# A change to a kernel

A Trainium2 kernel in raw Bass. Each change is traced through the code before it is run; then its result is given, and at the end why.

## The inputs

From the reference program:

~~~python
D_MODEL = 1024
BATCH = 1
SEQ = 512
DEPTH = 2
DEC_BATCH = 8
DEC_SEQ = 8
PAST_LEN = 2048
PAGE_SIZE = 128
HEAD_DIM = 64
N_MIXERS = 4
H_A = D_MODEL // (N_MIXERS * HEAD_DIM)
H_B = D_MODEL // (N_MIXERS * HEAD_DIM)
H_C = D_MODEL // (N_MIXERS * HEAD_DIM)
H_D = D_MODEL // (N_MIXERS * HEAD_DIM)
MIX_WIDTH = (H_A + H_B + H_C + H_D) * HEAD_DIM
DK_B = HEAD_DIM // 2
GLA_RANK = 16
GLA_TAU = 16.0
CHUNK = 64
Q_BLOCK = 128
ROPE_THETA = 500000.0
ROPE_DIMS = HEAD_DIM // 4
DILATIONS = ((128, 1), (512, 4), (2048, 16))
MAX_WINDOW = 2048
SB_BIAS_INIT = -6.0
D_FF = 2 * D_MODEL
EPS = 1e-6
PROJ_SIZES = (
    H_A * HEAD_DIM, H_A * HEAD_DIM, H_A * HEAD_DIM, H_A, H_A, H_A * HEAD_DIM,
    H_B * DK_B, H_B * DK_B, H_B * HEAD_DIM, H_B * HEAD_DIM, GLA_RANK,
    H_C * HEAD_DIM, H_C * HEAD_DIM, H_C * HEAD_DIM,
    H_D * HEAD_DIM, H_D * HEAD_DIM, H_D * HEAD_DIM,
)
N_IN = sum(PROJ_SIZES)
kernel_name = "hybrid_mlstm_gla_dilated_stickbreak_decoder_step"
~~~

The reference program's inputs, by name, type and shape:

~~~text
x_prompt: float32 [1, 512, 1024]
x_sample: float32 [8, 8, 1024]
cache_sb_k: float32 [2, 160, 128, 4, 64]
cache_sb_v: float32 [2, 160, 128, 4, 64]
page_table: int32 [8, 16]
cache_win_k: float32 [2, 8, 2048, 4, 64]
cache_win_v: float32 [2, 8, 2048, 4, 64]
state_mlstm_c: float32 [2, 8, 4, 64, 64]
state_mlstm_n: float32 [2, 8, 4, 64]
state_mlstm_m: float32 [2, 8, 4]
state_gla_s: float32 [2, 8, 4, 32, 64]
g_ffn1_pre: float32 [2, 1024]
w_ffn1_in: float32 [2, 1024, 4096]
w_ffn1_out: float32 [2, 2048, 1024]
g_ffn1_post: float32 [2, 1024]
g_mix_pre: float32 [2, 1024]
w_in: float32 [2, 1024, 3352]
b_ig: float32 [2, 4]
b_fg: float32 [2, 4]
g_head_a: float32 [2, 256]
w_gla_a2: float32 [2, 16, 128]
b_gla_a: float32 [2, 128]
g_head_b: float32 [2, 256]
b_sb: float32 [2, 4]
w_out: float32 [2, 1024, 1024]
g_mix_post: float32 [2, 1024]
g_ffn2_pre: float32 [2, 1024]
w_ffn2_in: float32 [2, 1024, 4096]
w_ffn2_out: float32 [2, 2048, 1024]
g_ffn2_post: float32 [2, 1024]
~~~

## The kernel

This version passes the check below. Parts that the changes do not touch are left out, as marked.

~~~python
from contextlib import ExitStack, contextmanager
import numpy as np
import concourse.bass as bass
from concourse import mybir
ALU = mybir.AluOpType
ACT = mybir.ActivationFunctionType
AX = mybir.AxisListType
F32 = mybir.dt.float32
I32 = mybir.dt.int32
F32R = mybir.dt.float32r
D_MODEL = 1024
SEQ = 512
DEPTH = 2
DEC_BATCH = 8
DEC_SEQ = 8
# ... lines 16 to 21 left out
DK_B = HD // 2
# ... lines 23 to 26 left out
EPS = 1e-6
ROPE_HALF = HD // 8
THETA = 500000.0
# ... lines 30 to 34 left out
NS = DEC_BATCH * DEC_SEQ
NT = SEQ + NS
PT_TILES = SEQ // P
TILES = PT_TILES + 1
ROWS = [P] * PT_TILES + [NS]
HALF = NT // 2
# ... lines 41 to 53 left out
PARTS = ((slice(0, P), slice(0, PT_TILES)), (slice(0, NS), slice(PT_TILES, TILES)))
def constants():
# ... lines 56 to 73 left out
    rs, rh, rq = p // (H * DEC_SEQ), p // DEC_SEQ % H, p % DEC_SEQ
# ... lines 75 to 93 left out
    first = (np.arange(NT) >= SEQ) & ((np.arange(NT) - SEQ) % DEC_SEQ == 0)
# ... lines 95 to 106 left out
    inv = np.float32(THETA) ** (-np.arange(ROPE_HALF, dtype=f) / np.float32(ROPE_HALF))
    pos = np.concatenate([np.arange(SEQ), PAST_LEN + np.arange(NS) % DEC_SEQ, np.zeros(P - NS)]).astype(f)
    ang = (pos[:, None] * inv[None, :].astype(f)).astype(f)
# ... lines 110 to 115 left out
        S = dict(**{s: st.enter_context(nc.semaphore(f"{name}_{s}")) for s in sems.split()})
# ... lines 117 to 145 left out
Y_SUM, X_SUM = 6, 7
LAST_BANK = X_SUM
# ... lines 148 to 152 left out
def half_of(half):
    return slice(half * HALF, (half + 1) * HALF)
# ... lines 155 to 168 left out
def load_project_first(sp, S, E, w_in, at, slot):
    w_v = w_in[bass.ds(at, 1)].rearrange("o (c p) f -> p (o c) f", p=P)
    (_, src, width), = BLOCKS[0][1]
    dst = E["w_raw"][:, slot].rearrange("p (c f) -> p c f", c=KC // 2)
    cs = slice(KC // 2 * slot, KC // 2 * (slot + 1))
# ... lines 174 to 180 stand in the diff
class Count:
    def __init__(self, tiles):
        self.tiles = tiles
    def at(self, f, half):
# ... lines 185 to 187 left out
def y_bank(E, units, q):
    return E["ps"][:, LAST_BANK if q == len(units) - 1 else q % 4, 0:HALF]
def y_adds(units, q):
    return sum(f > 0 for f, _ in units[:q])
def y_squares(act, E, S, F, units, q, fresh):
    f, half = units[q]
    if f == 0:
        dst = E["acc_y"][:, half_of(half)]
    else:
        dst = F["sq"][:, q % 2]
        if not fresh and q > 0 and y_adds(units, q - 1) > 0:
            act.wait_ge(S["y_added"], y_adds(units, q - 1))
    act.activation(dst, y_bank(E, units, q), ACT.Square).then_inc(S["y_squared"], 1)
    act.activation(E["Y"][:, f, half_of(half)], y_bank(E, units, q), ACT.Copy,
                   scale=E["gpost"][:, f:f + 1]).then_inc(S["y_gained"], 1)
def y_add(dve, E, S, F, units, q, fresh):
    f, half = units[q]
    if f > 0:
        acc = E["acc_y"][:, half_of(half)]
        dve.wait_ge(S["y_squared"], 1 if fresh else q + 1)
        if not fresh and y_adds(units, q) > 0:
            dve.wait_ge(S["y_added"], y_adds(units, q))
        dve.tensor_tensor(acc, acc, F["sq"][:, q % 2], ALU.add).then_inc(S["y_added"], 1)
def y_sum(pe, E, S, half, added):
    pe.wait_ge(S["y_added"], added)
    pe.matmul(E["ps"][:, Y_SUM, 0:HALF], E["mean"][:], E["acc_y"][:, half_of(half)], start=True, stop=True).then_inc(
        S["sum_done"], 1)
def y_rms_vector(dve, E, S, F, kind, half):
    if kind == "ffn":
# ... lines 217 to 232 stand in the diff
    for f, half in tiles:
        n, hs = N.at(f, half), half_of(half)
        if n >= 2:
            dve.wait_ge(S["x_new"], n - 1)
        dve.tensor_tensor(F["tmp"][:, n % 2], E["Y"][:, f, hs], E["inv_y"][:, hs], ALU.mult).then_inc(S["tmp_done"], 1)
        if low and (f, half) != tiles[0]:
            fin_low(dve, E, S, N, n - 1)
        dve.wait_ge(S["tmp_done"], n + 1)
        dve.tensor_tensor(E["X"][:, f, hs], E["X"][:, f, hs], F["tmp"][:, n % 2], ALU.add).then_inc(S["x_new"], 1)
    if low:
        fin_low(dve, E, S, N, n)
def fin_low(dve, E, S, N, n):
    f, half = N.tiles[n]
    hs = half_of(half)
    dve.wait_ge(S["h_hi"], n + 1)
    dve.scalar_tensor_tensor(E["h_lo"][:, f, hs], E["X"][:, f, hs], E["gpre"][:, f:f + 1],
                             E["h_hi"][:, f, hs].bitcast(F32), ALU.mult, ALU.subtract).then_inc(S["h_lo"], 1)
def fin_scalar(act, E, S, F, N, tiles):
    for f, half in tiles:
        n, hs = N.at(f, half), half_of(half)
        act.wait_ge(S["x_new"], n + 1)
        act.activation(E["h_hi"][:, f, hs], E["X"][:, f, hs], ACT.Copy, scale=E["gpre"][:, f:f + 1]).then_inc(S["h_hi"], 1)
        if f == 0:
            act.activation(E["acc_x"][:, hs], E["X"][:, f, hs], ACT.Square).then_inc(S["x_squared"], 1)
        else:
            if N.adds(n) >= 2:
                act.wait_ge(S["x_added"], N.adds(n) - 1)
            act.activation(F["xsq"][:, N.adds(n) % 2], E["X"][:, f, hs], ACT.Square).then_inc(S["x_squared"], 1)
def fin_gpsimd(pool, E, S, F, N, tiles):
    for f, half in tiles:
        if f > 0:
            n, hs = N.at(f, half), half_of(half)
            pool.wait_ge(S["x_squared"], n + 1)
            if N.adds(n) > 0:
# ... lines 267 to 286 stand in the diff
OPEN = Count(LATE_TILES + SECOND_TILES)
# ... lines 288 to 309 stand in the diff
        pe.wait_ge(So["h_lo"], OPEN.at(f, half) + 1)
def out_units(nk):
    if nk == FF:
        return [(f, half) for f in range(KC - 2) for half in range(2)] + [(f, half) for half in range(2)
# ... lines 314 to 316 left out
    return max(units.index((f, half)) for f in fs for half in range(2))
def first_half_end(units):
    return max(q for q, (f, half) in enumerate(units) if half == 0)
# ... lines 320 to 330 left out
def post_tensor(pe, E, S, St, a_hi, a_lo, nk, base, warm, operand):
    units = out_units(nk)
    width = SLOT // nk
    first = first_half_end(units)
    for q, (f, half) in enumerate(units):
        n, hs = base + f * P // width, half_of(half)
        pe.wait_ge(S["w_lo"], n + 1 - warm)
        if 4 <= q < len(units) - 1:
            pe.wait_ge(St["y_gained"], q - 3)
        hi, lo = (E[x][:, n % 2].rearrange("p (k n) -> p k n", k=nk) for x in ("w_hi", "w_lo"))
        cols = slice(f * P % width, f * P % width + P)
        for k in range(nk):
# ... lines 343 to 345 left out
            if q == first + 1 and k == 7 and nk > 8:
                y_sum(pe, E, St, 0, y_adds(units, first + 1))
        mm.then_inc(S["y_done"], 1)
        if q == first + 1 and nk == 8:
            y_sum(pe, E, St, 0, y_adds(units, first + 1))
# ... lines 351 to 355 left out
def chunks_after(units, nk, base, q):
    return [base + m + 2 for m in range(D_MODEL * nk // SLOT - 2)
            if out_last(units, [f for f in range(KC) if f * P * nk // SLOT == m]) == q]
def post_scalar(act, E, S, St, F, nk, base, warm, kind):
# ... lines 360 to 372 stand in the diff
        upto = AHEAD * (x + 1) // (len(rest) + 1)
        fin_scalar(act, E, St, F, TAIL, EARLY_TILES[done:upto])
        done = upto
        act.wait_ge(S["y_done"], q + 1)
        y_squares(act, E, St, F, units, q, False)
    fin_scalar(act, E, St, F, TAIL, EARLY_TILES[done:])
# ... lines 379 to 383 left out
def post_vector(dve, E, S, St, F, nk, base, warm, kind):
    units = out_units(nk)
    first = first_half_end(units)
    rest = range(first + 1, len(units) - 1)
    for q in range(first + 1):
        y_add(dve, E, St, F, units, q, False)
# ... lines 390 to 396 stand in the diff
        upto = AHEAD * (x + 1) // (len(rest) + 1)
        fin_vector(dve, E, St, F, TAIL, EARLY_TILES[done:upto])
        done = upto
        y_add(dve, E, St, F, units, q, False)
    fin_vector(dve, E, St, F, TAIL, EARLY_TILES[done:])
    split_lo(dve, S, E, 0, base + D_MODEL * nk // SLOT + 1 - warm)
STAGE_SEMS = (WEIGHT_SEMS + " ".join(f"open_{n}" for n in FIN_SEMS.split()) + " "
              + " ".join(f"tail_{n}" for n in FIN_SEMS.split()) + " y_done post_gain_loaded pre_gain_loaded ")
def opening(S):
    return {n: S["open_" + n] for n in FIN_SEMS.split()}
def ending(S):
    return {n: S["tail_" + n] for n in FIN_SEMS.split()}
# ... lines 409 to 418 left out
AQ, BQ, BK, CQ, DQ, AK, CK, DK = 0, 2, 3, 4, 6, 8, 8, 12
# ... lines 420 to 422 left out
QK_SCALE = HD ** -0.5
PAIR = (0, 2, 4, 2)
def ffn(nc, E, l, name, w_in, w_out, g_post, kind, g_next, at_next, load_next):
    sems = STAGE_SEMS + "unit_done scaled silu_done a_done a_hi a_lo"
    with stage(nc, name, sems) as (S, sb, block):
        So, St = opening(S), ending(S)
        F = fin_buffers(sb)
        a_hi = sb("a_hi", [P, FF, NT], F32R)
        a_lo = sb("a_lo", [P, FF, NT], F32R)
        gate = sb("gate", [P, 4, HALF])
        inv_x = sb("inv_x", [P, NT])
        @block.sync
        def _(sp):
# ... lines 436 to 438 left out
            sp.wait_ge(So["y_gained"], 1)
            sp.dma_start(E["gpost"][:], layer_cols(g_post, l), allow_slow_non_contiguous=True).then_inc(
                S["post_gain_loaded"], 16)
            sp.wait_ge(So["h_lo"], len(OPEN.tiles))
# ... lines 443 to 453 left out
        def _(pe):
            def unit(i, j, first):
                slot, half = j % 2, j // 2
                n, hs = 2 * i + slot, half_of(half)
                if not first:
# ... lines 459 to 465 left out
                for b in range(2):
                    for c in range(KC):
                        if first and b == 0 and j % 2 == 0:
                            open_operand(pe, So, c, half)
                        mm = split_products(pe, E["ps"][:, PAIR[j] + b, 0:HALF], hi[:, b, c], lo[:, b, c],
                                            E["h_hi"][:, c, hs], E["h_lo"][:, c, hs], c == 0, c == KC - 1)
                    if first and j == 0 and b == 0:
# ... lines 473 to 481 stand in the diff
                for j in range(4):
                    unit(i, j, False)
            def operand(q, k, half):
                if q < 2 and k == 0:
                    pe.wait_ge(S["a_lo"], 2 * FF - 2 + 2 * half)
            post_tensor(pe, E, S, St, a_hi, a_lo, FF, FF, 1, operand)
        def a_part(x, i, j):
            n = 2 * i + j % 2
            return x[:, bass.ds(n, 1), half_of(j // 2)].rearrange("p o n -> p (o n)")
# ... lines 491 to 493 left out
        def _(act):
# ... lines 495 to 497 left out
                act.wait_ge(S["a_done"], 4 * i + j + 1)
                act.activation(a_part(a_hi, i, j), gate[:, j, :], ACT.Copy).then_inc(S["a_hi"], 1)
            def split(i, slot):
# ... lines 501 to 510 stand in the diff
            split(0, 1)
            with act.Fori(1, FF // 2) as i:
                unit(i, 0)
# ... lines 514 to 518 left out
            post_scalar(act, E, S, St, F, FF, FF, 1, "ffn")
        @block.vector
        def _(dve):
            def unit(i, j):
                unit_wait(dve, i, j)
                dve.tensor_tensor(gate[:, j, :], E["ps"][:, PAIR[j], 0:HALF], inv_x[:, half_of(j // 2)],
                                  ALU.mult).then_inc(S["scaled"], 1)
                dve.wait_ge(S["silu_done"], 4 * i + j + 1)
                dve.tensor_tensor(gate[:, j, :], gate[:, j, :], E["ps"][:, PAIR[j] + 1, 0:HALF],
                                  ALU.mult).then_inc(S["a_done"], 1)
# ... lines 529 to 538 stand in the diff
            unit(0, 3)
            split_lo(dve, S, E, 1, 3)
            with dve.Fori(1, FF // 2) as i:
                unit(i, 0)
# ... lines 543 to 547 left out
            post_vector(dve, E, S, St, F, FF, FF, 1, "ffn")
        @block.gpsimd
        def _(pool):
            fin_gpsimd(pool, E, So, F, OPEN, LATE_TILES + SECOND_TILES)
            fin_gpsimd(pool, E, St, F, TAIL, EARLY_TILES)
def project(nc, E, M, l, w_in, kind):
    sems = (WEIGHT_SEMS + " ".join(f"open_{n}" for n in FIN_SEMS.split())
            + " unit_done act_out dve_out ones_set spilled col_sums col_rms col_inv")
# ... lines 556 to 558 left out
    with stage(nc, "pr", sems) as (S, sb, block):
        So = opening(S)
        F = fin_buffers(sb)
        inv_x = sb("inv_x", [P, NT])
        inv_col = sb("inv_col", [P, 2, TILES])
        rms_col = sb("rms_col", [P, TILES])
# ... lines 565 to 583 left out
        def _(sp):
            for b, (kind_, parts) in enumerate(BLOCKS):
                if b == 0:
                    continue
                if b == 4:
                    sp.wait_ge(So["x_new"], len(OPEN.tiles))
# ... lines 590 to 611 left out
        def _(pool):
            fin_gpsimd(pool, E, So, F, OPEN, LATE_TILES + SECOND_TILES)
            pool.wait_ge(So["x_added"], OPEN_ADDS[1])
# ... lines 615 to 620 left out
        def _(pe):
# ... lines 622 to 627 left out
            def products(u, hc, first):
                b, kind_, m, half = units[u]
                hi, lo = (E[x][:, hc].rearrange("p (c f) -> p c f", c=KH) for x in ("w_hi", "w_lo"))
                hs = half_of(half)
                for c in range(KH):
                    cc = KH * hc + c
                    if first:
                        open_operand(pe, So, cc, half)
                    if kind_ == "rows":
                        out = E["ps"][:ROWS[m], u % BANKS, 0:512]
                        ops = (E["h_hi"][:, cc, tok(m)], E["h_lo"][:, cc, tok(m)], hi[:, c, :], lo[:, c, :])
                    else:
# ... lines 640 to 642 left out
                        out = E["ps"][:cols.stop - cols.start, u % BANKS, 0:HALF]
                        ops = (hi[:, c, cols], lo[:, c, cols], E["h_hi"][:, cc, hs], E["h_lo"][:, cc, hs])
                    mm = split_products(pe, out, *ops, cc == 0, cc == KC - 1)
                return mm
            for b, mine in enumerate(numbers):
                groups = (mine[:4], mine[4:]) if len(mine) > BANKS else (mine,)
                for g, group in enumerate(groups):
                    for hc in range(2):
# ... lines 651 to 653 left out
                        for u in group:
# ... lines 655 to 657 left out
                            if u == mine[-1]:
                                mm.then_inc(S["chunk_done"], 1)
                            elif hc == 1:
                                mm.then_inc(S["unit_done"], 1)
# ... lines 662 to 668 stand in the diff
                                       stop=True, skip_group_check=True)
                    mm.then_inc(S["col_sums"], 1)
        def unit_wait(eng, u):
            b = units[u][0]
# ... lines 673 to 676 left out
        def copies(u):
            b, kind_, m, half = units[u]
            hs = half_of(half)
            bank = E["ps"][:, u % BANKS, :]
            if kind_ == "turned":
                tile = tiles_of[b][m]
                scale = {AK: QK_SCALE, AK + 2: QK_SCALE, BQ: DK_B ** -0.5, DQ: QK_SCALE, DQ + 1: QK_SCALE}.get(tile, 1.0)
                if tile >= KC:
                    return [(slice(0, HD), M["TR"][0:HD, tile, hs], bank[0:HD, 0:HALF], scale),
                            (slice(HD, P), M["TR"][HD:P, tile + 1, hs], bank[HD:P, 0:HALF], scale)]
                return [(slice(0, P), M["TR"][:, tile, hs], bank[:, 0:HALF], scale)]
            if kind_ == "gates":
                return [(slice(0, GATE_ROWS), M["gates"][:, hs], bank[:GATE_ROWS, 0:HALF], 1.0)]
# ... lines 690 to 698 left out
        def column(m, scale):
            return inv_col[0:ROWS[m], 0 if scale == 1.0 else 1, m:m + 1]
        @block.scalar
        def _(act):
            def split(n):
# ... lines 704 to 719 stand in the diff
                        unit_wait(act, u)
                        if b >= 5:
                            act.wait_ge(S["spilled"], 16)
                        for _rs, out, src, scale in copies(u):
                            ins = act.activation(out, src, ACT.Copy, scale=column(units[u][2], scale))
# ... lines 725 to 728 left out
        def _(dve):
            def evict(u):
# ... lines 731 to 733 left out
                    dve.wait_ge(S["spilled"], 16)
                for rs, out, src, scale in copies(u):
                    if kind_ == "rows":
                        ins = dve.tensor_scalar(out, src, column(m, scale), None, ALU.mult)
# ... lines 738 to 744 stand in the diff
                mine = [u for u in numbers[b] if u in by_dve]
                if len(numbers[b]) > BANKS:
                    for u in mine[:4]:
# ... lines 748 to 761 stand in the diff
                            S["col_inv"], 1)
                    dve.wait_ge(S["col_inv"], 4)
                for u in mine:
                    evict(u)
# ... lines 766 to 793 left out
def paced(first, last, weights):
    total, plan, seen = sum(weights), [], 0
    for w in weights:
        seen += w
        plan.append(first + round((last - first) * seen / total))
    return plan
def rotary(nc, E, M, l, O, C, side, plan):
    with stage(nc, "ro", "consts dve_step turned_q turned_k act_out dve_out rotated") as (S, sb, block):
# ... lines 802 to 812 left out
        def vector_program(dve):
            step = stepper(dve, S["dve_step"])
            dve.wait_ge(S["consts"], 32)
            for rs, ts in PARTS:
# ... lines 817 to 828 left out
            for rs, ts in PARTS:
# ... lines 830 to 842 left out
        def scalar_program(act):
            yield
            yield
            for n in range(2 * TILES):
                t, pair = n // 2, n % 2
                act.wait_ge(S["turned_q"], n + 1)
                act.activation(M["CQT"][:, pair, tok(t)], E["ps"][:, n % 2, 0:ROWS[t]], ACT.Copy,
                               scale=QK_SCALE).then_inc(S["act_out"], 1)
# ... lines 851 to 886 left out
def head_vector(dve, S, B, h, gate):
    n = len(PARTS)
    for rs, ts in PARTS:
        dve.tensor_tensor(B["sq"][rs, ts], h[rs, ts], h[rs, ts], ALU.mult).then_inc(S["squared"], 1)
    dve.wait_ge(S["squared"], n)
    for rs, ts in PARTS:
        dve.tensor_reduce(B["ssq"][rs, ts, :], B["sq"][rs, ts].rearrange("p t (h d) -> p t h d", h=H), AX.X,
                          ALU.add).then_inc(S["ssq_done"], 1)
    yield
    dve.wait_ge(S["root_done"], n)
    for rs, ts in PARTS:
        dve.reciprocal(B["ssq"][rs, ts, :], B["ssq"][rs, ts, :]).then_inc(S["root_inv_done"], 1)
    dve.wait_ge(S["root_inv_done"], n)
    for rs, ts in PARTS:
# ... lines 901 to 904 left out
    for rs, ts in PARTS:
# ... lines 906 to 908 left out
def head_scalar(act, E, M, S, B, chunk, bank):
    act.wait_ge(S["ssq_done"], len(PARTS))
    for rs, ts in PARTS:
        act.activation(B["ssq"][rs, ts, :], B["ssq"][rs, ts, :], ACT.Sqrt, bias=E["eps"][rs, 0:1],
                       scale=1.0 / HD).then_inc(S["root_done"], 1)
# ... lines 914 to 921 left out
def head_tensor(pe, E, S, h, bank):
    yield
    yield
    pe.wait_ge(S["head_gated"], len(PARTS))
# ... lines 926 to 935 left out
def mlstm(nc, E, M, l, I, O, C, side, plan):
    sems = HEAD_SEMS + ("consts state bias gains dve_step cleared pe_step dve_to_act act_to_dve dve_to_pe "
# ... lines 938 to 941 left out
    with stage(nc, "ml", sems) as (S, sb, block):
# ... lines 943 to 977 left out
        ps = E["ps"]
        AUX, QB, BC, SC, OUT, PS, SS, NB = 3, 2, 0, 1, (2, 3), 2, (0, 1), 0
        first = SEQ
# ... lines 981 to 989 left out
        def sync_program(sp):
            sp.dma_start(b_i[:], layer_col(I["b_ig"], l)).then_inc(S["bias"], 16)
            sp.dma_start(b_f[GATE_F:GATE_F + H, :], layer_col(I["b_fg"], l)).then_inc(S["bias"], 16)
            with nc.allow_non_contiguous_dma(reason="32 stabilisers"):
                sp.dma_start(m0[:], I["state_mlstm_m"][bass.ds(l, 1)].rearrange("o r h -> h (o r)")).then_inc(S["bias"], 16)
# ... lines 995 to 1039 left out
        def vector_program(dve):
# ... lines 1041 to 1044 left out
            dve.wait_ge(S["bias"], 48)
            step(dve.tensor_scalar(ig[:], M["gates"][GATE_I:GATE_I + H, :], b_i[:, 0:1], None, ALU.add))
            dve.tensor_scalar(fy[:], M["gates"][GATE_F:GATE_F + H, :], b_f[GATE_F:GATE_F + H, 0:1], None,
                              ALU.add).then_inc(S["dve_to_act"], 1)
# ... lines 1049 to 1066 left out
            dve.tensor_tensor(ea[:].rearrange("p (r t) -> p r t", t=DEC_SEQ), s_rows(a),
                              m0[:].unsqueeze(2).to_broadcast([H, DEC_BATCH, DEC_SEQ]), ALU.add).then_inc(S["dve_to_act"], 1)
# ... lines 1069 to 1111 left out
            for h in range(H):
# ... lines 1113 to 1117 left out
                dve.tensor_tensor(c0[:, :, h, :], c0[:, :, h, :],
                                  ps[:, SS[h % 2], 0:4 * (HD + 1)].rearrange("p (q e) -> p q e", q=4), ALU.add).then_inc(S["s_state_added"], 1)
# ... lines 1120 to 1139 left out
        def scalar_program(act):
# ... lines 1141 to 1145 left out
            act.activation(sp_[:], sp_[:], ACT.Exp, scale=-1.0).then_inc(S["act_to_dve"], 1)
            act.wait_ge(S["act_to_dve"], 2)
            act.activation(sp_[:], sp_[:], ACT.Ln, bias=1.0).then_inc(S["act_to_dve"], 1)
# ... lines 1149 to 1151 left out
            act.activation(ws[:], ws[:], ACT.Exp).then_inc(S["exps_done"], 1)
            act.activation(em[:], m[:], ACT.Exp, scale=-1.0).then_inc(S["exps_done"], 1)
            act.activation(ea[:], ea[:], ACT.Exp).then_inc(S["exps_done"], 1)
# ... lines 1155 to 1159 left out
            for u, (h, c) in enumerate(units):
# ... lines 1161 to 1164 left out
                act.activation(ex[:r, u % 2, 0:w], ps[:r, BC, 0:w], ACT.Exp,
                               bias=cols[:r, 0, c, h:h + 1]).then_inc(S["weights_done"], 1)
# ... lines 1167 to 1296 left out
def gla(nc, E, M, l, I, O, C, side, plan):
# ... lines 1298 to 1302 left out
    with stage(nc, "gl", sems) as (S, sb, block):
# ... lines 1304 to 1322 left out
        bias = sb("bias", [P, 1])
# ... lines 1324 to 1327 left out
        ps = E["ps"]
# ... lines 1329 to 1333 left out
        def sync_program(sp):
            sp.dma_start(w2[:], I["w_gla_a2"][bass.ds(l, 1)].rearrange("o r n -> (o r) n")).then_inc(S["params"], 16)
            sp.dma_start(bias[:], layer_col(I["b_gla_a"], l)).then_inc(S["params"], 16)
# ... lines 1337 to 1365 left out
        def vector_program(dve):
# ... lines 1367 to 1373 left out
            for half in range(2):
                dve.tensor_scalar(y[:, half * HALF:(half + 1) * HALF], ps[:, PRE[half], 0:HALF], bias[:, 0:1], None,
                                  ALU.add).then_inc(S["y_ready"], 1)
# ... lines 1377 to 1409 left out
            for t, r in enumerate(ROWS):
# ... lines 1411 to 1420 left out
                if t < PT_TILES:
                    dve.wait_ge(S["update_done"], 2 * t + 2)
                    for j in range(2):
                        c = 2 * t + j
                        step(dve.tensor_tensor(upd[:], ps[:, UPD, j * W4:(j + 1) * W4], head_cols[:], ALU.mult))
                        dve.scalar_tensor_tensor(state[:, c + 1, :], state[:, c, :], whole[:, c:c + 1], upd[:],
                                                 ALU.mult, ALU.add).then_inc(S["state_new"], 1)
# ... lines 1428 to 1434 left out
            for s in range(DEC_BATCH):
                dve.wait_ge(S["s_update_done"], s + 1)
                step(dve.tensor_tensor(upd[:], ps[:, S_UPD[s % 2], 0:W4], head_cols[:], ALU.mult))
                dve.scalar_tensor_tensor(s_state[:, s, :], s_state[:, s, :], whole[:, NCH + s:NCH + s + 1], upd[:],
                                         ALU.mult, ALU.add).then_inc(S["s_state_new"], 1)
# ... lines 1440 to 1450 left out
        def scalar_program(act):
# ... lines 1452 to 1458 left out
            act.activation(sp_[:], sp_[:], ACT.Exp, scale=-1.0).then_inc(S["act_to_dve"], 1)
            act.wait_ge(S["act_to_dve"], 2)
            act.activation(sp_[:], sp_[:], ACT.Ln, bias=1.0).then_inc(S["act_to_dve"], 1)
# ... lines 1462 to 1464 left out
            act.activation(y[:], bsum[:], ACT.Exp).then_inc(S["exps_done"], 1)
            act.activation(e1[:], mid[:], ACT.Exp).then_inc(S["exps_done"], 1)
            act.wait_ge(S["exps_done"], 2)
            act.activation(mid[:], mid[:], ACT.Exp, scale=-1.0).then_inc(S["exps_done"], 1)
            act.activation(rest[:], rest[:], ACT.Exp).then_inc(S["exps_done"], 1)
            act.activation(whole[:], whole[:], ACT.Exp).then_inc(S["exps_done"], 1)
# ... lines 1471 to 1572 left out
    for u, (i, h, kind) in enumerate(PROMPT_UNITS):
# ... lines 1574 to 1582 left out
        for i, kind in final_at.get(t, ()):
# ... lines 1584 to 1590 left out
def prompt_attention(nc, E, M, l, I, O, C, side, plan):
    sems = ("consts scores_done z_ready negated row_ready abs_done exp_done ln_done f_done sum_done scanned a_ready "
# ... lines 1593 to 1599 left out
    earlier = {u: G["turned_units"][x - 2] if x >= 2 else None for x, u in enumerate(G["turned_units"])}
    final_no = {(k[1], k[2]): x for x, k in enumerate(G["finals"])}
    with stage(nc, "pa", sems) as (S, sb, block):
        ps = E["ps"]
        win_mask = sb("win_mask", [P, SEQ])
        strict = sb("strict", [P, P])
        bias = sb("bias", [P, H])
# ... lines 1607 to 1611 left out
        inv = sb("inv", [P, PT_TILES, H])
# ... lines 1613 to 1621 left out
        def sync_program(sp):
            sp.dma_start(win_mask[:], C["win_mask"]).then_inc(S["consts"], 16)
            sp.dma_start(strict[:], C["strict_mask"]).then_inc(S["consts"], 16)
            sp.dma_start(bias[:], layer_row(I["b_sb"], l)).then_inc(S["consts"], 16)
# ... lines 1626 to 1678 left out
        def vector_program(dve):
# ... lines 1680 to 1682 left out
            for t in range(G["ticks"]):
                u = t - 2
                if 0 <= u < len(units) and units[u][2] == "stick":
# ... lines 1686 to 1688 left out
                    dve.scalar_tensor_tensor(fu, zu, 0.0, fu, ALU.max, ALU.add).then_inc(S["f_done"], 1)
                    dve.wait_ge(S["f_done"], s + 1)
                    dve.tensor_tensor_scan(fu[:, ::-1], one[:, 0:1].to_broadcast([P, w]), fu[:, ::-1], 0.0,
                                           ALU.mult, ALU.add).then_inc(S["sum_done"], 1)
                    dve.wait_ge(S["sum_done"], s + 1)
                    dve.tensor_tensor(zu, zu, fu, ALU.subtract).then_inc(S["scanned"], 1)
                if t < len(units):
# ... lines 1696 to 1701 left out
                    if kind == "window":
                        dve.tensor_tensor_reduce(zt, score_bank(t), win_mask[:, SEQ - w:SEQ], op0=ALU.add, op1=ALU.min,
                                                 scale=-1.0, scalar=3e38, accum_out=mx[:, i, h:h + 1]
                                                 ).then_inc(S["z_ready"], 1)
                    else:
                        if i > 0:
                            dve.tensor_scalar(zt[:, 0:w - P], score_bank(t)[:, 0:w - P], bias[:, h:h + 1], None, ALU.add)
                        dve.scalar_tensor_tensor(zt[:, w - P:w], score_bank(t)[:, w - P:w], bias[:, h:h + 1], strict[:],
                                                 ALU.add, ALU.add).then_inc(S["z_ready"], 1)
                for u in G["out_at"].get(t, ()):
                    i, h, kind = units[u]
                    if h == H - 1:
                        x = final_no[i, kind]
                        if kind == "window":
                            dve.wait_ge(S["row_ready"], nth[u] + 1)
                            dve.reciprocal(inv[:, i], total[:, i]).then_inc(S["inverse"], 1)
# ... lines 1718 to 1729 left out
        def scalar_program(act):
            act.preload_act_table_set("natural_log_exp_and_others")
            for t in range(G["ticks"]):
                u = t - 2
                if 0 <= u < len(units) and units[u][2] == "stick":
                    zu = z[:, u % PZ, 0:width(u)]
                    act.wait_ge(S["scanned"], nth[u] + 1)
                    act.activation(zu, zu, ACT.Exp).then_inc(S["a_ready"], 1)
# ... lines 1738 to 1750 left out
                if t < len(units):
# ... lines 1752 to 1758 left out
                    else:
# ... lines 1760 to 1764 left out
                        act.activation(fu, fu, ACT.Exp, scale=-1.0).then_inc(S["exp_done"], 1)
                        act.wait_ge(S["exp_done"], s + 1)
                        act.activation(fu, fu, ACT.Ln, bias=1.0).then_inc(S["ln_done"], 1)
# ... lines 1768 to 1793 left out
def side_plan():
    passes, units, chunks = [], [], []
    nth = {"stick": 0, "window": 0}
    for p, (kind, g) in enumerate(SIDE_ORDER):
# ... lines 1798 to 1801 left out
        first, unit0 = len(chunks), len(units)
# ... lines 1803 to 1814 left out
        passes.append(dict(kind=kind, window=window, g=g, unit0=unit0, end=end, chunk0=first, chunks=len(groups),
                           row=nth["window"] if window else None))
# ... lines 1817 to 1867 left out
def sample_attention(nc, st, E, M, l, I, C):
    ps = E["ps"]
# ... lines 1870 to 1886 left out
    S = {s: st.enter_context(nc.semaphore(f"sa_{s}")) for s in sems.split()}
# ... lines 1888 to 2042 left out
    def value_unit(pe, m, n):
# ... lines 2044 to 2046 left out
        first = c["first"] and (n is None or n == c["unit0"])
# ... lines 2048 to 2107 left out
    def scalar_tick(act, t):
# ... lines 2109 to 2114 left out
        for c in weighed_at(t, 1):
            act.wait_ge(S["scanned"], c["stick"] + 1)
            act.activation(z_of(c), z_of(c), ACT.Exp).then_inc(S["a_ready"], 1)
        for c in weighed_at(t, 0):
# ... lines 2119 to 2124 left out
            act.activation(f_of(c), f_of(c), ACT.Exp, scale=-1.0).then_inc(S["exp_done"], 1)
            act.wait_ge(S["exp_done"], s + 1)
            act.activation(f_of(c), f_of(c), ACT.Ln, bias=1.0).then_inc(S["ln_done"], 1)
# ... lines 2128 to 2181 left out
    def vector_tick(dve, t):
# ... lines 2183 to 2194 left out
        for c in weighed_at(t, 1):
            s, w = c["stick"], c["width"]
            dve.wait_ge(S["ln_done"], s + 1)
            dve.scalar_tensor_tensor(f_of(c), z_of(c), 0.0, f_of(c), ALU.max, ALU.add).then_inc(S["f_done"], 1)
            dve.wait_ge(S["f_done"], s + 1)
            carried = 0.0 if c["first"] else f[:, (s - 1) % Z_SLOTS, 0:1]
            dve.tensor_tensor_scan(f_of(c)[:, ::-1], one[:, 0:1].to_broadcast([P, w]), f_of(c)[:, ::-1], carried,
                                   ALU.mult, ALU.add).then_inc(S["sum_done"], 1)
            dve.wait_ge(S["sum_done"], s + 1)
# ... lines 2204 to 2216 left out
        if t in G["ends"]:
# ... lines 2218 to 2220 left out
            if q["window"]:
                dve.wait_ge(S["row_ready"], q["row"] + 1)
                dve.reciprocal(total[:, q["g"]:q["g"] + 1], total[:, q["g"]:q["g"] + 1]).then_inc(S["inv_done"], 1)
                dve.wait_ge(S["inv_done"], q["row"] + 1)
# ... lines 2225 to 2232 left out
    return dict(S=S, zw=zw, ticks=G["ticks"], done=dict(sync=0, gpsimd=0, tensor=0, scalar=0, vector=0),
                keys=[landed(False, U - SLOTS + x) for x in range(SLOTS)], sync=sync_tick, gpsimd=gpsimd_tick, tensor=tensor_tick, scalar=scalar_tick, vector=vector_tick)
def finish_pages(nc, E, keys):
    with stage(nc, "se", "pages_moved") as (S, _sb, block):
# ... lines 2237 to 2243 left out
        def _(dve):
            dve.tensor_scalar(E["pages"][:], E["pages"][:], N_POOL, None, ALU.add).then_inc(S["pages_moved"], 1)
            dve.tensor_scalar(E["page_rows"][:], E["page_rows"][:], N_POOL * PAGE // SG, None, ALU.add).then_inc(S["pages_moved"], 1)
            dve.wait_ge(S["pages_moved"], 2)
def output(nc, E, M, l, I, g_next, load_next):
    with stage(nc, "ou", STAGE_SEMS + "mix_hi mix_lo x_loaded") as (S, sb, block):
        St = ending(S)
        F = fin_buffers(sb)
# ... lines 2252 to 2272 left out
        def _(act):
            for half in range(2):
                for c in range(KC):
                    act.activation(hi[:, c, half_of(half)], M["mixT"][:, c, half_of(half)], ACT.Copy).then_inc(S["mix_hi"], 1)
# ... lines 2277 to 2280 left out
        def _(dve):
            for half in range(2):
                for c in range(KC):
                    dve.wait_ge(S["mix_hi"], KC * half + c + 1)
                    dve.tensor_tensor(lo[:, c, half_of(half)], M["mixT"][:, c, half_of(half)],
                                      hi[:, c, half_of(half)].bitcast(F32), ALU.subtract).then_inc(S["mix_lo"], 1)
# ... lines 2287 to 2321 left out
def beginning(nc, E, I, C):
    sems = (WEIGHT_SEMS + " ".join(f"tail_{n}" for n in FIN_SEMS.split())
            + " loaded ident_loaded x0 x1 x2 x3 x4 cleared y_cleared rows_loaded widened turned act_out dve_out pre_gain_loaded")
    with stage(nc, "start", sems) as (S, sb, block):
        St = ending(S)
        F = fin_buffers(sb)
# ... lines 2328 to 2353 left out
        def _(pool):
            pool.memset(E["Y"][:], 0.0).then_inc(S["y_cleared"], 1)
            pool.memset(E["acc_y"], 0.0).then_inc(S["y_cleared"], 1)
            pool.memset(E["ev"], 1.0).then_inc(S["y_cleared"], 1)
            pool.memset(E["inv_y"], 1.0).then_inc(S["y_cleared"], 1)
            fin_gpsimd(pool, E, St, F, TAIL, EARLY_TILES)
# ... lines 2360 to 2375 left out
        def _(act):
# ... lines 2377 to 2381 left out
            fin_scalar(act, E, St, F, TAIL, EARLY_TILES)
# ... lines 2383 to 2386 left out
        def _(dve):
            dve.memset(E["ps"][:, LAST_BANK, :], 0.0)
            dve.memset(E["eps"][:], EPS)
# ... lines 2390 to 2399 left out
            fin_vector(dve, E, St, F, TAIL, EARLY_TILES)
# ... lines 2401 to 2404 left out
            dve.tensor_scalar(E["page_rows"][:], wide[:], PAGE // SG, lane[:, 0:1], ALU.mult, ALU.add)
def ending_stage(nc, E, O):
    sems = " ".join(f"open_{n}" for n in FIN_SEMS.split()) + " turned act_out dve_out stored"
    with stage(nc, "end", sems) as (S, sb, block):
        So = opening(S)
        F = fin_buffers(sb)
# ... lines 2411 to 2415 left out
        def _(pe):
            y_sum(pe, E, So, 1, 1)
            for t, r in enumerate(ROWS):
                pe.wait_ge(So["x_new"], len(LATE_TILES) if (t + 1) * P <= HALF else len(OPEN.tiles))
                for half in range(2):
                    if t >= 2:
                        pe.wait_ge(S["act_out"] if half == 0 else S["dve_out"], t - 1)
                    for c in range(4):
                        mm = pe.transpose(E["ps"][:r, 2 * (t % 2) + half, c * P:(c + 1) * P],
                                          E["X"][:, 4 * half + c, tok(t)], E["ident"][:])
# ... lines 2426 to 2433 stand in the diff
                act.activation(dst, src, ACT.Copy).then_inc(S["act_out"], 1)
        @block.vector
        def _(dve):
# ... lines 2437 to 2443 stand in the diff
                dst, src = turned_view(t, 1)
                dve.tensor_copy(dst, src).then_inc(S["dve_out"], 1)
        @block.sync
# ... lines 2447 to 2456 left out
def program(nc, I, O, C):
    with ExitStack() as ctx:
        def sb(n, shape, dt=F32):
            return ctx.enter_context(nc.sbuf_tensor(n, shape, dt))
        E = dict(
            x=sb("x", [P, TILES * D_MODEL]), room=ctx.enter_context(nc.sbuf_tensor("room", [P, 2 * KC * NT + 3 * 2 * SLOT], F32, side="right")),
            A=sb("A", [P, 4 * NT]), ident=sb("ident", [P, P]), mean=sb("mean", [P, P]), eps=sb("eps", [P, 1]),
# ... lines 2464 to 2466 left out
            ps=ctx.enter_context(nc.psum_tensor("ps", [P, 8, 512], F32)))
        E["X"], E["rows"] = carve(E["x"], 0, [P, KC, NT]), carve(E["x"], 0, [P, TILES, D_MODEL])
        E["h_hi"] = place(nc, "h_hi", ROOM, [P, KC, NT], F32R)
        E["h_lo"] = place(nc, "h_lo", ROOM + 4 * KC * NT, [P, KC, NT], F32R)
# ... lines 2471 to 2474 left out
        for k, n in enumerate(("acc_x", "acc_y", "ev", "inv_y")):
# ... lines 2476 to 2479 left out
        with nc.Fori(0, DEPTH) as l:
            ffn(nc, E, l, "f1", I["w_ffn1_in"], I["w_ffn1_out"], I["g_ffn1_post"], "ffn", I["g_mix_pre"], l,
# ... lines 2482 to 2484 left out
            ffn(nc, E, l, "f2", I["w_ffn2_in"], I["w_ffn2_out"], I["g_ffn2_post"], "mix", I["g_ffn1_pre"], after,
# ... lines 2486 to 2507 left out
    arrays, I, O, C = {}, {}, {}, {}
# ... lines 2509 to 2511 left out
        I[name] = nc.dram_tensor(f"in_{name}", a.shape, mybir.dt.from_np(a.dtype), kind="ExternalInput").ap()
# ... lines 2513 to 2520 left out
~~~

## The check

Each version is built for the chip and then run in the instruction-level simulator with its race detector on. The run must end, and the outputs must be finite and agree with the reference within bounds. A version can fail by a data race, a semaphore race, a deadlock, NaN or inf, wrong values, a read of memory that it has not written, or a refusal by the build. The simulator fills memory that was never written with NaN and refuses most reads of bytes that still belong to an earlier tile.

## Change 1, to the kernel above

~~~diff
--- before.py
+++ after.py
@@ -174,7 +174,7 @@
     for x in range(2):
         sp.dma_start(dst[:, :, x * 256:(x + 1) * 256], w_v[:, cs, src + x * 256:src + (x + 1) * 256]).then_inc(
             raw_sem(S, slot), 16)
-FIN_SEMS = "y_squared y_gained y_added sum_done t_ready rms_done inv_done tmp_done x_new h_hi h_lo x_squared x_added "
+FIN_SEMS = "y_squared y_gained y_added sum_done t_ready log_done ev_done inv_done tmp_done x_new h_hi h_lo x_squared x_added "
 def fin_buffers(sb):
     return dict(sq=sb("y_sq", [P, 2, HALF]), t=sb("t", [P, 2, HALF]), tmp=sb("tmp", [P, 2, HALF]),
                 xsq=sb("x_sq", [P, 2, HALF]))
@@ -217,16 +217,16 @@
         dve.wait_ge(S["sum_done"], 1)
         dve.scalar_tensor_tensor(F["t"][:, 0], E["ps"][:, Y_SUM, 0:HALF], 4.0, E["ev"][:, half_of(half)], ALU.mult,
                                  ALU.add).then_inc(S["t_ready"], 1)
-def y_rms_scalar(act, E, S, F, kind):
+def y_rms_scalar(act, E, S, F, kind, half):
     if kind == "ffn":
         act.wait_ge(S["t_ready"], 1)
-        act.activation(F["t"][:, 0], F["t"][:, 0], ACT.Sqrt).then_inc(S["rms_done"], 1)
+        act.activation(F["t"][:, 0], F["t"][:, 0], ACT.Ln).then_inc(S["log_done"], 1)
     else:
         act.wait_ge(S["sum_done"], 1)
-        act.activation(F["t"][:, 0], E["ps"][:, Y_SUM, 0:HALF], ACT.Sqrt, bias=E["eps"][:, 0:1]).then_inc(S["rms_done"], 1)
-def y_inverse(dve, E, S, F, half, units_done):
-    dve.wait_ge(S["rms_done"], 1)
-    dve.reciprocal(E["inv_y"][:, half_of(half)], F["t"][:, 0]).then_inc(S["inv_done"], 1)
+        act.activation(F["t"][:, 0], E["ps"][:, Y_SUM, 0:HALF], ACT.Ln, bias=E["eps"][:, 0:1]).then_inc(S["log_done"], 1)
+    act.wait_ge(S["log_done"], 1)
+    act.activation(E["inv_y"][:, half_of(half)], F["t"][:, 0], ACT.Exp, scale=-0.5).then_inc(S["inv_done"], 1)
+def y_inverse(dve, S, units_done):
     dve.wait_ge(S["inv_done"], 1)
     dve.wait_ge(S["y_gained"], units_done)
 def fin_vector(dve, E, S, F, N, tiles, low=True):
@@ -267,20 +267,24 @@
                 pool.wait_ge(S["x_added"], N.adds(n))
             pool.tensor_tensor(E["acc_x"][:, hs], E["acc_x"][:, hs], F["xsq"][:, N.adds(n) % 2], ALU.add).then_inc(
                 S["x_added"], 1)
-def x_sum(pe, E, S, half, added):
+def x_sum(pe, E, S, half, added, ev):
     pe.wait_ge(S["x_added"], added)
     if half == 1:
-        pe.wait_ge(S["inv_done"], 2)
+        pe.wait_ge(S["log_done"], 2)
+        if ev:
+            pe.wait_ge(S["ev_done"], 1)
     pe.matmul(E["ps"][:, X_SUM, 0:HALF], E["mean"][:], E["acc_x"][:, half_of(half)], start=True, stop=True).then_inc(
         S["sum_done"], 1)
-def x_rms_scalar(act, E, S, F, sums):
-    act.wait_ge(S["sum_done"], sums)
-    act.activation(F["t"][:, 1], E["ps"][:, X_SUM, 0:HALF], ACT.Sqrt, bias=E["eps"][:, 0:1]).then_inc(S["rms_done"], 1)
-def x_inverse(dve, E, S, F, inv, half, ev):
-    dve.wait_ge(S["rms_done"], 2 + half)
-    if ev:
-        dve.tensor_scalar(E["ev"][:, half_of(half)], E["ps"][:, X_SUM, 0:HALF], 4.0 * EPS, 4.0 * EPS * EPS, ALU.mult, ALU.add)
-    dve.reciprocal(inv[:, half_of(half)], F["t"][:, 1]).then_inc(S["inv_done"], 1)
+def x_rms_scalar(act, E, S, F, inv, half):
+    act.wait_ge(S["sum_done"], 2 + half)
+    act.activation(F["t"][:, 1], E["ps"][:, X_SUM, 0:HALF], ACT.Ln, bias=E["eps"][:, 0:1]).then_inc(S["log_done"], 1)
+    act.wait_ge(S["log_done"], 2 + half)
+    act.activation(inv[:, half_of(half)], F["t"][:, 1], ACT.Exp, scale=-0.5).then_inc(S["inv_done"], 1)
+def x_ev(dve, E, S, half):
+    dve.wait_ge(S["log_done"], 2 + half)
+    dve.tensor_scalar(E["ev"][:, half_of(half)], E["ps"][:, X_SUM, 0:HALF], 4.0 * EPS, 4.0 * EPS * EPS, ALU.mult,
+                      ALU.add).then_inc(S["ev_done"], 1)
+ROOT_TABLES = "natural_log_exp_and_others"
 LATE_TILES = [(f, 0) for f in range(AHEAD, KC)]
 EARLY_TILES = [(f, 0) for f in range(AHEAD)]
 SECOND_TILES = [(f, 1) for f in range(KC)]
@@ -288,22 +292,24 @@
 TAIL = Count(EARLY_TILES)
 OPEN_ADDS = (len(LATE_TILES), len(LATE_TILES) + KC - 1)
 LAST_UNIT = [(KC - 1, 0)] * 15 + [(KC - 1, 1)]
-def open_scalar(act, E, S, So, F, kind):
+def open_scalar(act, E, S, So, F, kind, inv_x):
+    act.preload_act_table_set(ROOT_TABLES)
     y_squares(act, E, So, F, LAST_UNIT, 15, True)
     split_hi(act, S, E, 1)
     fin_scalar(act, E, So, F, OPEN, LATE_TILES)
-    y_rms_scalar(act, E, So, F, kind)
+    y_rms_scalar(act, E, So, F, kind, 1)
     fin_scalar(act, E, So, F, OPEN, SECOND_TILES[:4])
-    x_rms_scalar(act, E, So, F, 2)
+    x_rms_scalar(act, E, So, F, inv_x, 0)
     fin_scalar(act, E, So, F, OPEN, SECOND_TILES[4:])
-def open_vector(dve, E, S, So, F, kind, inv_x, ev):
+def open_vector(dve, E, S, So, F, kind, ev):
     y_add(dve, E, So, F, LAST_UNIT, 15, True)
     fin_vector(dve, E, So, F, OPEN, LATE_TILES)
     y_rms_vector(dve, E, So, F, kind, 1)
     split_lo(dve, S, E, 1, 1)
-    y_inverse(dve, E, So, F, 1, 1)
+    y_inverse(dve, So, 1)
     fin_vector(dve, E, So, F, OPEN, SECOND_TILES[:4])
-    x_inverse(dve, E, So, F, inv_x, 0, ev)
+    if ev:
+        x_ev(dve, E, So, 0)
     fin_vector(dve, E, So, F, OPEN, SECOND_TILES[4:])
 def open_operand(pe, So, f, half):
     if (f, half) in OPEN.tiles:
@@ -360,13 +366,14 @@
     units = out_units(nk)
     first = first_half_end(units)
     rest = range(first + 1, len(units) - 1)
+    act.preload_act_table_set(ROOT_TABLES)
     act.wait_ge(S["post_gain_loaded"], 16)
     for q in range(first + 1):
         act.wait_ge(S["y_done"], q + 1)
         y_squares(act, E, St, F, units, q, False)
         for n in chunks_after(units, nk, base, q):
             post_split(act, S, E, units, nk, base, warm, n)
-    y_rms_scalar(act, E, St, F, kind)
+    y_rms_scalar(act, E, St, F, kind, 0)
     act.wait_ge(S["pre_gain_loaded"], 16)
     done = 0
     for x, q in enumerate(rest):
@@ -390,7 +397,7 @@
         for n in chunks_after(units, nk, base, q):
             split_lo(dve, S, E, n % 2, n + 1 - warm)
     y_rms_vector(dve, E, St, F, kind, 0)
-    y_inverse(dve, E, St, F, 0, first + 1)
+    y_inverse(dve, St, first + 1)
     dve.wait_ge(S["pre_gain_loaded"], 16)
     done = 0
     for x, q in enumerate(rest):
@@ -473,9 +480,9 @@
                         y_sum(pe, E, So, 1, 1)
                 mm.then_inc(S["unit_done"] if half == 0 else S["chunk_done"], 1)
                 if first and j == 0:
-                    x_sum(pe, E, So, 0, OPEN_ADDS[0])
+                    x_sum(pe, E, So, 0, OPEN_ADDS[0], True)
                 if first and j == 2:
-                    x_sum(pe, E, So, 1, OPEN_ADDS[1])
+                    x_sum(pe, E, So, 1, OPEN_ADDS[1], True)
             for j in range(4):
                 unit(0, j, True)
             with pe.Fori(1, FF // 2) as i:
@@ -501,10 +508,10 @@
                 act.wait_ge(raw_sem(S, slot), 32 * i + 32)
                 act.wait_ge(S["chunk_done"], 2 * i + slot + 1)
                 split_hi(act, S, E, slot)
-            open_scalar(act, E, S, So, F, kind)
+            open_scalar(act, E, S, So, F, kind, inv_x)
             unit(0, 0)
             unit(0, 1)
-            x_rms_scalar(act, E, So, F, 3)
+            x_rms_scalar(act, E, So, F, inv_x, 1)
             unit(0, 2)
             split(0, 0)
             unit(0, 3)
@@ -529,10 +536,11 @@
                 dve.wait_ge(S["a_hi"], 4 * i + j + 1)
                 dve.tensor_tensor(a_part(a_lo, i, j), gate[:, j, :], a_part(a_hi, i, j).bitcast(F32),
                                   ALU.subtract).then_inc(S["a_lo"], 1)
-            open_vector(dve, E, S, So, F, kind, inv_x, True)
+            open_vector(dve, E, S, So, F, kind, True)
+            dve.wait_ge(So["inv_done"], 2)
             unit(0, 0)
             unit(0, 1)
-            x_inverse(dve, E, So, F, inv_x, 1, True)
+            x_ev(dve, E, So, 1)
             dve.wait_ge(So["inv_done"], 3)
             unit(0, 2)
             split_lo(dve, S, E, 0, 2)
@@ -662,7 +670,7 @@
                             if b == 0 and g == 0 and hc == 0 and u == group[1]:
                                 y_sum(pe, E, So, 1, 1)
                         if b == 0 and hc == 0:
-                            x_sum(pe, E, So, g, OPEN_ADDS[g])
+                            x_sum(pe, E, So, g, OPEN_ADDS[g], False)
                 if b == 0:
                     for t, r in enumerate(ROWS):
                         mm = pe.matmul(E["ps"][:r, Y_SUM, t:t + 1], E["acc_x"][:, tok(t)], E["mean"][:, 0:1], start=True,
@@ -704,16 +712,19 @@
                 act.wait_ge(raw_sem(S, n % 2), raw_count(n))
                 act.wait_ge(S["chunk_done"], n - 1)
                 split_hi(act, S, E, n % 2)
-            open_scalar(act, E, S, So, F, kind)
-            x_rms_scalar(act, E, So, F, 3)
+            open_scalar(act, E, S, So, F, kind, inv_x)
+            x_rms_scalar(act, E, So, F, inv_x, 1)
             for b in range(len(BLOCKS)):
                 if b + 1 < len(BLOCKS):
                     split(2 * b + 2)
                 if b == 1:
                     act.wait_ge(S["col_sums"], 1)
                     for rs, ts in PARTS:
-                        act.activation(rms_col[rs, ts], E["ps"][rs, Y_SUM, ts], ACT.Sqrt,
+                        act.activation(rms_col[rs, ts], E["ps"][rs, Y_SUM, ts], ACT.Ln,
                                        bias=E["eps"][rs, 0:1]).then_inc(S["col_rms"], 1)
+                    act.wait_ge(S["col_rms"], 2)
+                    for rs, ts in PARTS:
+                        act.activation(inv_col[rs, 0, ts], rms_col[rs, ts], ACT.Exp, scale=-0.5).then_inc(S["col_inv"], 1)
                     act.wait_ge(S["col_inv"], 4)
                 for u in numbers[b]:
                     if u in by_act:
@@ -738,7 +749,7 @@
                     else:
                         ins = dve.scalar_tensor_tensor(out, src, scale, inv_x[rs, half_of(half)], ALU.mult, ALU.mult)
                 ins.then_inc(S["dve_out"], 1)
-            open_vector(dve, E, S, So, F, kind, inv_x, False)
+            open_vector(dve, E, S, So, F, kind, False)
             dve.wait_ge(So["inv_done"], 2)
             dve.memset(M["VA"][:, :, :, HD:HD + 1], 1.0).then_inc(S["ones_set"], 1)
             for b in range(len(BLOCKS)):
@@ -748,14 +759,10 @@
                         evict(u)
                     mine = mine[4:]
                 if b == 0:
-                    x_inverse(dve, E, So, F, inv_x, 1, False)
                     dve.wait_ge(So["inv_done"], 3)
                 if b + 1 < len(BLOCKS):
                     split_lo(dve, S, E, 0, 2 * b + 2)
                 if b == 1:
-                    dve.wait_ge(S["col_rms"], 2)
-                    for rs, ts in PARTS:
-                        dve.reciprocal(inv_col[rs, 0, ts], rms_col[rs, ts]).then_inc(S["col_inv"], 1)
                     dve.wait_ge(S["col_inv"], 2)
                     for rs, ts in PARTS:
                         dve.tensor_scalar(inv_col[rs, 1, ts], inv_col[rs, 0, ts], QK_SCALE, None, ALU.mult).then_inc(
@@ -2426,8 +2433,9 @@
                     mm.then_inc(S["turned"], 1)
         @block.scalar
         def _(act):
+            act.preload_act_table_set(ROOT_TABLES)
             y_squares(act, E, So, F, LAST_UNIT, 15, True)
-            y_rms_scalar(act, E, So, F, "ffn")
+            y_rms_scalar(act, E, So, F, "ffn", 1)
             for t in range(TILES):
                 act.wait_ge(S["turned"], 2 * t + 1)
                 dst, src = turned_view(t, 0)
@@ -2437,7 +2445,7 @@
             y_add(dve, E, So, F, LAST_UNIT, 15, True)
             fin_vector(dve, E, So, F, OPEN, LATE_TILES, False)
             y_rms_vector(dve, E, So, F, "ffn", 1)
-            y_inverse(dve, E, So, F, 1, 1)
+            y_inverse(dve, So, 1)
             fin_vector(dve, E, So, F, OPEN, SECOND_TILES, False)
             for t in range(TILES):
                 dve.wait_ge(S["turned"], 2 * t + 2)
~~~

### Trace

1. The diff, in order.
 - `FIN_SEMS`: drops `rms_done`, adds `log_done` and `ev_done`.
 - `y_rms_scalar`: Ln into `F["t"][:, 0]` from Y_SUM (bank 6) or in place, then Exp at scale -0.5 into `inv_y`. `y_inverse` keeps only its waits.
 - `x_sum`: for half 1, waits `log_done` 2 and, if `ev`, `ev_done` 1. It writes bank 7.
 - `x_rms_scalar`: Ln of bank 7 into `t[:, 1]`, Exp into `inv_x`. `x_ev` is the old `ev` write with its own increment.
 - `open_scalar`, `open_vector`, `post_scalar`, `post_vector`: new arguments, a table preload on ScalarE, and no reciprocals.
 - ffn: `x_sum(..., True)`, the inverse moves to ScalarE, VectorE waits `inv_done` 2 before `unit(0, 0)`.
 - project: `x_sum(..., False)`, `rms_col` by Ln and `inv_col[.., 0, ..]` by Exp on ScalarE. VectorE keeps waits on `col_inv`.
 - `ending_stage`: preload, new arguments.

2. Arithmetic. exp(-0.5 ln v) equals 1/sqrt(v). The mix form passes `bias=E["eps"]` to Ln, so v = mean + eps. The ffn form has 4·mean + `ev` already in `t`. In the first ffn, `acc_y` is 0 and `ev` is 1.0 from the memsets, so Ln gives 0 and Exp gives 1, and no log of zero arises. Later arguments contain eps or 4·EPS·EPS = 4e-12, both normal positive floats. The Trainium skill measures exp at up to 165 ULP, about 2e-5 relative, and lists sqrt at 58 ULP. Does this exceed the bounds? The bounds are not printed, and an error of that size is small; residual risk only.

3. Same-engine read after write on ScalarE. Ln of y increments `log_done` to 1, and `act.wait_ge(S["log_done"], 1)` precedes Exp. For x half 0, Ln makes 2 and the wait is `2 + half` = 2. For half 1 both are 3. The tail set has its own semaphore and reaches 1 only. Each Exp sees its Ln landed.

4. The order of increments. In ffn, ScalarE runs y (log 1, inv 1), x half 0 (log 2, inv 2), then after `unit(0, 1)` x half 1 (log 3, inv 3). VectorE waits inv 1 in `y_inverse`, inv 2 before `unit(0, 0)`, inv 3 before `unit(0, 2)`. Unit j uses half j // 2, so units 0 and 1 read half 0 and units 2 and 3 half 1. `inv_x` now comes from another engine, and the new wait at 2 is present. In project, `inv_done` 2 is awaited after `open_vector`, and 3 after the first four evictions at b == 0. Which units those four are depends partly on omitted lines, but the position of the 3 matches where the half-1 inverse was formerly made.

5. Bank 7. Readers of x half 0 are ScalarE's Ln and VectorE's `x_ev`. Do they collide? `dve.wait_ge(S["log_done"], 2 + half)` orders `x_ev` after Ln, and the following Exp reads SBUF `t`. TensorE's half-1 sum waits `log_done` 2 and `ev_done` 1 in ffn, so both reads are finished. In project there is no `x_ev`, and `log_done` 2 suffices. For half 1, `x_ev` waits 3. TensorE next writes bank 7 for the last output unit, long after VectorE's later `a_lo` increments; the skill gives VectorE a strict FIFO, and those increments follow `x_ev` on that queue.

6. Bank 6. In ffn kind, VectorE reads Y_SUM, then ScalarE works only on `t`. In mix kind ScalarE's Ln reads it. The project column sums overwrite bank 6 from TensorE after x_sum 1, which waited `log_done` 2, later than the y Ln (1) and the VectorE read behind `t_ready`. Closed.

7. Overwrites of `t`. `t[:, 1]` is read by Exp of half 0 and written by Ln of half 1, and TensorE no longer waits for that read. Is it still protected? Both are on ScalarE, and in ffn the waits of `fin_scalar` and of the units between give the order. In project, `fin_scalar` of `SECOND_TILES[4:]` stands between: the four activation pairs there wait on `x_new` from VectorE, and Ln of half 1 waits `sum_done` 3, which needs `x_added` from them. In ffn VectorE's `inv_done` 2 wait adds a further chain. `t[:, 0]` is rewritten by VectorE in the tail only after VectorE passed opening `inv_done` 1.

8. `inv_y` is now written by ScalarE. The half-0 write in `post_scalar` follows reads by opening `fin_vector(LATE_TILES)`; ScalarE's `fin_scalar` waited `x_new` for each of those tiles, and `x_new` comes from the add after the multiply that reads `inv_y`. The half-1 write in the opening happens while VectorE reads only half 0, and its half-1 reads wait `inv_done` 1. Earlier half-1 readers belong to an earlier stage. The tail's new half-0 value is read after tail `inv_done` 1.

9. `ev`. Opening `y_rms_vector` half 1 reads `ev` half 1 before `x_ev` half 1 overwrites it, both on VectorE. The tail read of half 0 follows `x_ev` half 0: TensorE's x_sum 1 waited `ev_done` 1, its `sum_done` 3 releases the half-1 Ln, and VectorE waits `log_done` 3 and `inv_done` 3 before going on. So the write has landed. Half 1 is read in a later stage. `ev_done` goes to 2 with the only wait at 1; the second increment sits behind `log_done` 3, which sits behind TensorE's wait. No ambiguous wait.

10. Deadlock in ffn. TensorE: unit 0, x_sum 0, unit 1, unit 2, x_sum 1, unit 3. x_sum 1 needs log 2 and ev 1. Log 2 needs `sum_done` 2 and ScalarE past `SECOND_TILES[:4]`, which needs VectorE past `inv_done` 1, which needs the y Exp, which needs `sum_done` 1 from unit 0. `x_ev` half 0 needs log 2 only. ScalarE's half-1 Ln follows its units 0 and 1, and these need VectorE's units 0 and 1, released by inv 2. VectorE's `x_ev` half 1 follows the same two units. No cycle.

11. Project columns. `PARTS` gives two Ln writes (`col_rms` 2), a ScalarE wait for 2, and two Exp writes (`col_inv` 2). VectorE waits 2, writes the scaled pair (`col_inv` 4), both engines wait 4. VectorE increments only after both ScalarE ones, so neither wait is ambiguous. The operands are `[128, 4]` and `[64, 1]` on both sides. ScalarE reaches the block without a new VectorE dependency, and the removed `col_rms` wait on VectorE is implied by `col_inv` 2.

12. Tables. Ln and Exp share `natural_log_exp_and_others` by the skill, and the existing attention stage preloads that name. ffn also runs a silu between Ln calls; the skill says a back-end pass loads before any activation that needs another set, and Sqrt already forced such changes. The three preloads stand outside the inner `Fori` bodies.

13. Names and resources. Every printed use of `rms_done` in this family is replaced, `col_rms` is a separate name, and call arities match in ffn, project, open, post and ending. `ending_stage` waits inv 1 with `log_done` and `inv_done` in its `open_` set. Two such sets gain one semaphore each in a stage. No new SBUF tile is made.

14. Weighing. No fault followed from the steps. The riskiest new access is TensorE's half-1 write of bank 7, since it no longer waits for the inverse; `pe.wait_ge(S["log_done"], 2)` with `pe.wait_ge(S["ev_done"], 1)` closes it. What remains is table handling and accuracy. The forecast is that the version passes.

Verdict before the run: it passes the check (chance of passing: 88 in 100).

### Result

The version passed the check. It also gave the right result on a Trainium2 chip.

## Why change 1 passed

A near version failed with a data race:

~~~text
PsumBankConflict: PSUM bank conflict (core 0): DVE READ(ps) and the earlier Activation READ(ps) both use PSUM bank 7, partitions 0-31, and nothing orders them: the earlier instruction is Activation instruction #36 and engine DVE is only synchronized with Activation instructions through #34.
Prior Instruction I-1737 : ACT Activation wait:S[f1_open_sum_done]>=2 out=[dt.float32@f1_t_set+288:[[576, 128], [1, 288]]] in=[dt.float32@ps_set+3584:[[4096, 128], [1, 288]], dt.float32@eps_set:[[1, 128], [1, 1]], 1, 0] func=ActivationFunctionType.Ln  update:S[f1_open_log_done]++1
[cut]
~~~

From that version to this one:

~~~diff
--- before.py
+++ after.py
@@ -282,5 +282,5 @@
     act.activation(inv[:, half_of(half)], F["t"][:, 1], ACT.Exp, scale=-0.5).then_inc(S["inv_done"], 1)
 def x_ev(dve, E, S, half):
-    dve.wait_ge(S["sum_done"], 2 + half)
+    dve.wait_ge(S["log_done"], 2 + half)
     dve.tensor_scalar(E["ev"][:, half_of(half)], E["ps"][:, X_SUM, 0:HALF], 4.0 * EPS, 4.0 * EPS * EPS, ALU.mult,
                       ALU.add).then_inc(S["ev_done"], 1)
~~~

The easiest place to break was the pair of readers of PSUM bank 7 (`X_SUM`) in the ffn opening. ScalarE takes Ln of it in `x_rms_scalar`, and VectorE reads it in `x_ev` for `E["ev"]`. The matmul's `sum_done` makes both ready at once, and waiting on it orders neither reader behind the other.

The passing code has `dve.wait_ge(S["log_done"], 2 + half)` in `x_ev`. The Ln itself increments `log_done`, to 2 for half 0 and to 3 for half 1, so VectorE reads after Ln has finished. The Exp that follows reads `t` in SBUF, not the bank.

The near version waited there on `sum_done`. Its message names that pair: a DVE READ of `ps` against Activation I-1737, func Ln, waiting `f1_open_sum_done>=2`, in bank 7, partitions 0-31. It says DVE was synchronized with Activation only through #34, while the Ln is #36.

The deciding rule is in the message and in the Trainium skill's PSUM page: two engines may not use one bank and quadrant at once, reads against reads included. On trn2 the page measured the collision as status 1004 with mostly wrong read data.

TensorE's half-1 write of bank 7 is held by `pe.wait_ge(S["log_done"], 2)` and, in ffn, `pe.wait_ge(S["ev_done"], 1)`.

The trace in hindsight. The forecast was right. Step 5 decided it: it asked whether Ln and `x_ev` collide and closed that with the `log_done` wait, the very line the near version lacks. Step 14 ranked TensorE's half-1 write as riskier; the near run shows the reader pair is the one that broke.

Step 8 is false in "happens while VectorE reads only half 0": in ffn and project `fin_scalar` over `LATE_TILES` has already waited for every late `x_new`, and in `ending_stage` the y Ln waits for `t_ready`, which VectorE gives after its late tiles, so those `inv_y` reads are finished before the y Exp.

The pass settles step 2's doubt about bounds, and the right result on the chip settles step 12's about tables, for this test's inputs. Step 4 leaned partly on left-out eviction lines, and step 5 did not check project's `u % BANKS` against bank 7, since `BANKS` is left out.

To carry over. When a reciprocal moves off VectorE and a second engine still reads the same PSUM bank, check that this reader waits on the first reader's completion, not just on the matmul that feeds both.
